# A change to a kernel

A Trainium2 kernel in Tile. Each change is traced through the code before it is run; then its result is given, and at the end why.

## The inputs

From the reference program:

~~~python
D_MODEL = 1024
BATCH = 1
SEQ = 1024
DEPTH = 2
CTX_LEN = 256
GRID_W = 64
N_EVEN = (DEPTH + 1) // 2
N_ODD = DEPTH // 2
RMS_EPS = 1e-6
NEG_INF = -1e30
MOD_INIT = 0.5
SSD_HEADS = 16
SSD_HEAD_DIM = 64
SSD_INNER = SSD_HEADS * SSD_HEAD_DIM
SSD_GROUPS = 2
SSD_STATE = 128
SSD_CONV_W = 3
SSD_CHUNK = 128
DT_MIN = 0.001
DT_MAX = 0.1
SSD_GN = SSD_GROUPS * SSD_STATE
NA_HEADS = 16
NA_HEAD_DIM = 64
NA_INNER = NA_HEADS * NA_HEAD_DIM
NA_WIN_R = 8
NA_WIN_C = 16
NA_QBLOCK = 16
NA_KCOLS = 2 * NA_WIN_C
SC_INNER = D_MODEL
SC_CONV_W = 3
D_FF = 4 * D_MODEL
OFF_X = 0
OFF_B = OFF_X + SSD_INNER
OFF_DT = OFF_B + SSD_GN
OFF_K = OFF_DT + 2 * SSD_HEADS
OFF_V = OFF_K + NA_INNER
OFF_C = OFF_V + NA_INNER
OFF_Z = OFF_C + SSD_GN
OFF_Q = OFF_Z + SSD_INNER
IN0_COLS = OFF_Q + NA_INNER
CONV0_CH = SSD_INNER + 2 * SSD_GN
kernel_name = "hybrid_ssd_natten_shortconv_dit"
~~~

The reference program's inputs, by name, type and shape:

~~~text
x: float32 [1, 1024, 1024]
c: float32 [1, 1024]
ctx: float32 [1, 256, 1024]
c_ctx: float32 [1024]
mod_w: float32 [2, 1024, 6144]
mod_b: float32 [2, 6144]
norm_mix_w: float32 [2, 1024]
norm_mlp_w: float32 [2, 1024]
mlp_w1: float32 [2, 1024, 4096]
mlp_w2: float32 [2, 4096, 1024]
ssdna_in_w: float32 [1, 1024, 5664]
ssdna_conv_w: float32 [1, 3, 1536]
ssdna_conv_b: float32 [1, 1536]
ssd_dt_bias: float32 [1, 2, 16]
ssd_a_log: float32 [1, 2, 16]
ssd_d: float32 [1, 16]
ssd_norm_w: float32 [1, 1024]
na_rpb: float32 [1, 16, 15, 31]
ssdna_out_w: float32 [1, 2048, 1024]
sc_in_w: float32 [1, 1024, 3072]
sc_conv_w: float32 [1, 3, 1024]
sc_out_w: float32 [1, 1024, 1024]
final_norm_w: float32 [1024]
~~~

## The kernel

This version passes the check below. Parts that the changes do not touch are left out, as marked.

~~~python
from contextlib import ExitStack
import numpy as np
import concourse.bass as bass
import concourse.tile as tile
from concourse import mybir
F32 = mybir.dt.float32
F32R = mybir.dt.float32r
AF = mybir.ActivationFunctionType
OP = mybir.AluOpType
PSUM = bass.MemoryType.PSUM
DRAM = bass.MemoryType.DRAM
D = 1024
S = 1024
NCTX = 256
T = S + NCTX
EPS = 1e-6
BIG = 1e30
NCH = 10
_VEC = {}
_n = 0
for _name, _w in (("c", 8), ("cctx", 8), ("modb", 96), ("nmix", 16), ("nmlp", 16), ("nfin", 8),
                  ("nssd", 8), ("dskip", 8), ("cw0", 12), ("cw1", 12), ("cw2", 12), ("cb", 12),
# ... lines 23 to 25 left out
NVEC = _n
OFF_B, OFF_DT, OFF_K = 1024, 1280, 1312
OFF_V, OFF_C, OFF_Z, OFF_Q = 2336, 3360, 3616, 4640
IN_BLOCKS = ([i * 128 for i in range(10)] + [OFF_C, OFF_C + 128, OFF_DT]
             + [OFF_Z + i * 128 for i in range(8)] + [OFF_Q + i * 128 for i in range(8)]
             + [OFF_K + i * 128 for i in range(8)] + [OFF_V + i * 128 for i in range(8)])
BLK_X, BLK_B, BLK_C, BLK_DT, BLK_Z, BLK_Q, BLK_K, BLK_V = 0, 8, 10, 12, 13, 21, 29, 37
def body(nc, tc, a, out, dump=None):
    ctx = ExitStack()
    sbuf = lambda name, bufs=1, stack=None: (stack or ctx).enter_context(
        tc.tile_pool(name=name, bufs=bufs, reuse_waits="tile"))
    psum = lambda name, bufs, stack: stack.enter_context(
        tc.tile_pool(name=name, bufs=bufs, space=PSUM, reuse_waits="tile"))
    cp = sbuf("consts")
    dp = ctx.enter_context(tc.tile_pool(name="scratch", bufs=1, space=DRAM))
    vec = cp.tile([128, NVEC], F32, name="vec")
    nc.sync.dma_start(vec, a["vecs"])
    rows = cp.tile([128, 64], F32, name="rows")
    tri = cp.tile([128, 2, 128], F32, name="tri")
    ident = cp.tile([128, 128], F32, name="ident")
    ones = cp.tile([128, 128], F32, name="ones")
    nc.vector.memset(ones, 1.0)
    neghalf = cp.tile([128, 4], F32, name="neghalf")
    nc.vector.memset(neghalf, -0.5)
    V = lambda name, i: vec[:, _VEC[name][0] + i:_VEC[name][0] + i + 1]
    VS = lambda name: vec[:, _VEC[name][0]:_VEC[name][1]]
    modv = cp.tile([128, 96], F32, name="modv")
    MV = lambda l, i, k: modv[:, l * 48 + i * 8 + k:l * 48 + i * 8 + k + 1]
    MVS = lambda l, i: modv[:, l * 48 + i * 8:l * 48 + i * 8 + 8]
    s1v = cp.tile([128, 48], F32, name="s1v")
    modc = cp.tile([128, 16], F32, name="modc")
    sc = cp.tile([128, 2, 8], F32, name="sc")
    def split(hi, lo, src):
        nc.scalar.copy(hi, src)
        nc.vector.tensor_sub(lo, src, hi.bitcast(F32))
    class Weights:
        def __init__(self, pool, srcs, wf, wh):
            self.pool, self.srcs, self.wf, self.wh = pool, srcs, wf, wh
            self.ready, self.n = [], 0
        def prefetch(self, n):
            while len(self.ready) < n and self.n < len(self.srcs):
                wf = self.pool.tile([128, 4, 128], F32, name="wf", bufs=self.wf)
                nc.sync.dma_start(wf, self.srcs[self.n])
                h = self.pool.tile([128, 4, 128], F32R, name="wh", bufs=self.wh)
                l = self.pool.tile([128, 4, 128], F32R, name="wl", bufs=self.wh)
                split(h, l, wf)
                self.ready.append((h, l))
                self.n += 1
        def take(self, n):
            self.prefetch(n)
            got, self.ready = self.ready[:n], self.ready[n:]
            return got
    halves = lambda src, kb: [src[:, i * 4:i * 4 + 4] for i in range(kb // 4)]
    def gemm(ps, ws, xs):
        n = len(xs)
        for k in range(n):
            wh, wl = ws[k // 4]
            wh, wl = wh[:, k % 4], wl[:, k % 4]
            xh, xl = xs[k]
            nc.tensor.matmul(ps, wh, xh, start=k == 0, stop=False)
            nc.tensor.matmul(ps, wh, xl, start=False, stop=False)
            nc.tensor.matmul(ps, wl, xh, start=False, stop=k == n - 1)
    def rstd_bcast(pool, alloc, acc, n):
        nt = n // 128
        p1 = alloc()
        for t in range(nt):
            nc.tensor.matmul(p1[:, t:t + 1], acc[:, t * 128:t * 128 + 128], ones[:, 0:1], start=True, stop=True)
        ms = pool.tile([128, 4], F32, name="ms", bufs=2)
        nc.vector.tensor_scalar(ms[:, :nt], p1[:, :nt], 1.0 / D, EPS, op0=OP.mult, op1=OP.add)
        r = pool.tile([128, 4], F32, name="rs", bufs=2)
        nc.gpsimd.tensor_tensor(r[:, :nt], ms[:, :nt], neghalf[:, :nt], op=OP.pow)
        t1 = pool.tile([128, 4], F32, name="nt", bufs=2)
        nc.vector.tensor_mul(t1[:, :nt], r[:, :nt], r[:, :nt])
        nc.vector.tensor_mul(t1[:, :nt], t1[:, :nt], ms[:, :nt])
        nc.vector.tensor_scalar(t1[:, :nt], t1[:, :nt], -0.5, 1.5, op0=OP.mult, op1=OP.add)
        nc.vector.tensor_mul(r[:, :nt], r[:, :nt], t1[:, :nt])
        pb = alloc()
        for t in range(nt):
            dg = pool.tile([128, 128], F32, name="dg", bufs=2)
            nc.vector.tensor_scalar(dg, ident, r[:, t:t + 1], None, op0=OP.mult)
            nc.tensor.matmul(pb[:, t * 128:t * 128 + 128], ones, dg, start=True, stop=True)
        return pb
    def sumsq(pool, acc, k, src, n):
        if k == 0:
            nc.scalar.activation(acc, src, AF.Square)
        else:
            sq = pool.tile([128, 512], F32, name="xr", bufs=3)
            nc.scalar.activation(sq[:, :n], src, AF.Square)
            nc.vector.tensor_add(acc, acc, sq[:, :n])
    def norm_apply(pool, src, pb, s1, sh, hi, lo, n):
        xr = pool.tile([128, 512], F32, name="xr", bufs=3)
        nc.vector.tensor_mul(xr[:, :n], src, pb[:, :n])
        nc.scalar.activation(xr[:, :n], xr[:, :n], AF.Identity, bias=sh, scale=s1)
        split(hi, lo, xr[:, :n])
    def mod_cols(pool, alloc, l, c0, w=256):
        mw = pool.tile([128, 8, w], F32, name="mw", bufs=1)
        nc.sync.dma_start(mw, a["mod_w"][l].rearrange("(k p) c -> p k c", p=128)[:, :, c0:c0 + w])
        acc = pool.tile([128, w], F32, name="macc", bufs=1)
        nc.vector.tensor_scalar(acc, mw[:, 0], sc[:, 0, 0:1], None, op0=OP.mult)
        for k in range(1, 8):
            nc.vector.scalar_tensor_tensor(acc, mw[:, k], sc[:, 0, k:k + 1], acc, op0=OP.mult, op1=OP.add)
        p = alloc()
        n = w // 128
        for b in range(n):
            nc.tensor.matmul(p[:, b:b + 1], acc[:, b * 128:b * 128 + 128], ones[:, 0:1], start=True, stop=True)
        o = l * 48 + c0 // 128
        nc.vector.tensor_add(modv[:, o:o + n], p[:, :n], VS("modb")[:, o:o + n])
    def scale1(dst, scale, w):
        nc.vector.scalar_tensor_tensor(dst, scale, 1.0, w, op0=OP.add, op1=OP.mult)
    th_ = cp.tile([128, 2, 8], F32, name="th0")
    cc = vec[:, 0:16].rearrange("p (s k) -> p s k", s=2)
    nc.scalar.activation(th_, cc, AF.Tanh, scale=0.5)
    nc.vector.scalar_tensor_tensor(sc, th_, 1.0, cc, op0=OP.add, op1=OP.mult)
    nc.vector.tensor_scalar(sc, sc, 0.5, None, op0=OP.mult)
    hconv = cp.tile([128, 48], F32, name="hconv")
    nc.vector.tensor_scalar(hconv, vec[:, _VEC["cw0"][0]:_VEC["cb"][1]], 0.5, None, op0=OP.mult)
    L0 = ExitStack()
    blocks = [(BLK_DT, 3), (BLK_B, 3), (BLK_B + 1, 3), (BLK_C, 2), (BLK_C + 1, 2)]
# ... lines 144 to 146 left out
    W = Weights(sbuf("w0", 1, L0), [h for b, _ in blocks for h in halves(a["in_w"][b], 8)], 2, 3)
    blocks = iter(blocks)
    hp = sbuf("h0", 1, L0)
    hh = [hp.tile([128, T], F32R, name=f"hh{k}") for k in range(8)]
    hl = [hp.tile([128, T], F32R, name=f"hl{k}") for k in range(8)]
    pst = ExitStack()
    pp = psum("ps", 1, pst)
    G = lambda: pp.tile([128, 512], F32, name="g", tag="g", bufs=4)
    R = lambda shape=(128, 512): pp.tile(list(shape), F32, name="r", tag="r", bufs=4)
    with ExitStack() as st:
        sp = sbuf("start", 1, st)
        xt = [sp.tile([128, 8, 512], F32, name=f"x{t}") for t in range(2)]
        xc = sp.tile([128, 8, 256], F32, name="xc")
        xin = a["xT"].rearrange("(k p) s -> p k s", p=128)
        mwin = a["mod_w"][0].rearrange("(k p) (i c) -> p k i c", p=128, c=1024)
        mws = []
        def load_mod(k):
            mw = sp.tile([128, 8, 2, 128], F32, name="mw0", bufs=4)
            for i in range(2):
                nc.sync.dma_start(mw[:, :, i], mwin[:, :, i, k * 128:k * 128 + 128])
            mws.append(mw)
        nc.sync.dma_start(xt[0], xin[:, :, 0:512])
        nc.sync.dma_start(ident, a["ident"])
        load_mod(0)
        nc.sync.dma_start(xt[1], xin[:, :, 512:1024])
        load_mod(1)
        nc.sync.dma_start(xc, a["ctxT"].rearrange("(k p) s -> p k s", p=128))
        for k in range(2, 8):
            load_mod(k)
        nc.sync.dma_start(rows, a["rows"])
        nc.sync.dma_start(tri, a["tri"])
        segs = [(xt[0], 0, 512), (xt[1], 512, 512), (xc, 1024, 256)]
        rbs = []
        for x, o, n in segs:
            acc = sp.tile([128, 512], F32, name="acc", bufs=2)
            for k in range(8):
                sumsq(sp, acc[:, :n], k, x[:, k], n)
            pb = rstd_bcast(sp, R, acc, n)
            rb = sp.tile([128, 512], F32, name="rb", bufs=3)
            nc.scalar.copy(rb[:, :n], pb[:, :n])
            rbs.append(rb)
        mb = VS("modb")
        for k in range(8):
            p = R()
            for i in range(2):
                for kk in range(8):
                    nc.tensor.matmul(p[:, i * 2:i * 2 + 2], mws[k][:, kk, i], sc[:, :, kk], start=kk == 0, stop=kk == 7)
            pv = p[:, 0:4].rearrange("p (i s) -> p s i", s=2)
            mk = mb[:, k:16:8]
            nc.vector.tensor_add(modv[:, k:16:8], pv[:, 0], mk)
            nc.vector.tensor_add(modc[:, k:16:8], pv[:, 1], mk)
            scale1(s1v[:, k:k + 1], MV(0, 1, k), V("nmix", k))
            scale1(s1v[:, 8 + k:9 + k], modc[:, 8 + k:9 + k], V("nmix", k))
            for (x, o, n), rb in zip(segs, rbs):
                if o < 1024:
                    s1, sh = s1v[:, k:k + 1], MV(0, 0, k)
                else:
                    s1, sh = s1v[:, 8 + k:9 + k], modc[:, k:k + 1]
                norm_apply(sp, x[:, k], rb, s1, sh, hh[k][:, o:o + n], hl[k][:, o:o + n], n)
    SEG = ((0, 512), (512, 512), (1024, 256))
    perm = lambda t, i: t[:, 0:1024].rearrange("p (r b c) -> p b r c", r=16, b=8)[:, 4 * i:4 * i + 4]
    def in_block(b, permuted=False):
        blk, nseg = next(blocks)
        assert blk == b
        ws = W.take(2)
        for i in range(nseg):
            o, n = SEG[i]
            ps = G()
            if permuted and i < 2:
                xs = [(perm(hh[k], i), perm(hl[k], i)) for k in range(8)]
            else:
                xs = [(hh[k][:, o:o + n], hl[k][:, o:o + n]) for k in range(8)]
            if i == nseg - 1:
                W.prefetch(1)
            gemm(ps[:, :n], ws, xs)
            if i == nseg - 1:
                W.prefetch(2)
            yield i, o, n, ps
    xtok = dp.tile([NCH, 128, 1024], F32, name="xtok")
    xTs = dp.tile([8, 128, 1024], F32, name="xTs")
    sz = dp.tile([8, 128, 1024], F32, name="sz")
    yoff = dp.tile([8, 128, 1024], F32, name="yoff")
    yssd = dp.tile([8, 128, 1024], F32, name="yssd")
    yna = dp.tile([8, 128, 1024], F32, name="yna")
    qd = dp.tile([2, 8, 128, S], F32, name="qd")
    kd = dp.tile([2, 8, 128, T], F32, name="kd")
    vd = dp.tile([8, 128, NCH, 2, 128], F32, name="vd")
    aTd = dp.tile([32, 1024], F32, name="aTd")
    eaTd = dp.tile([32, 1024], F32, name="eaTd")
    ep = sbuf("evict", 1, L0)
    with ExitStack() as st:
        EV = lambda dtype=F32: ep.tile([128, 512], dtype, name="ev", bufs=4)
        bp = sbuf("ssd", 1, st)
        BT = [bp.tile([128, T], F32, name=f"BT{g}") for g in range(2)]
        CT = [bp.tile([128, S], F32, name=f"CT{g}") for g in range(2)]
        btok = bp.tile([128, NCH, 256], F32, name="btok")
        dt = bp.tile([128, 2, NCH, 16], F32, name="dt")
        acu = bp.tile([128, 2, NCH, 16], F32, name="acu")
        wj = bp.tile([128, 2, NCH, 16], F32, name="wj")
        dec = bp.tile([128, 2, NCH, 16], F32, name="dec")
        s2 = ExitStack()
        dtp = sbuf("steps", 1, s2)
        vp = sbuf("conv", 1, s2)
        def conv_gemm(b, u):
            for col in (0, 1025, 1026, 1283):
                nc.gpsimd.memset(u[:, col:col + 1], 0.0)
            for i, o, n, ps in in_block(b):
                nc.scalar.copy(u[:, o + 1 + 2 * (i == 2):][:, :n], ps[:, :n])
        def conv(u, j, outs):
            w = 1282 if len(outs) == 2 else 1024
            t = vp.tile([128, 1282], F32, name="ct", bufs=2)
            nc.scalar.activation(t[:, :w], u[:, 1:1 + w], AF.Identity, bias=hconv[:, 36 + j:37 + j],
                                 scale=hconv[:, 12 + j:13 + j])
            nc.vector.scalar_tensor_tensor(t[:, :w], u[:, 0:w], hconv[:, j:j + 1], t[:, :w], op0=OP.mult, op1=OP.add)
            nc.vector.scalar_tensor_tensor(t[:, :w], u[:, 2:2 + w], hconv[:, 24 + j:25 + j], t[:, :w],
                                           op0=OP.mult, op1=OP.add)
            nc.scalar.activation(u[:, :w], t[:, :w], AF.Tanh)
            for dst, o in zip(outs, (0, 1026)):
                n = dst.shape[-1]
                nc.vector.scalar_tensor_tensor(dst, u[:, o:o + n], 1.0, t[:, o:o + n], op0=OP.add, op1=OP.mult)
        def to_tok(dst, src):
            for c0 in (0, 4, 8):
                n = min(4, NCH - c0)
                p = R((128, 4, 128))
                for c in range(n):
                    nc.tensor.transpose(p[:, c], src[:, (c0 + c) * 128:(c0 + c) * 128 + 128], ident)
                nc.scalar.copy(dst[:, c0:c0 + n], p[:, :n])
        def filler():
            for j in range(8):
                for i, o, n, ps in in_block(BLK_Z + j):
                    zt, tz = EV(), EV()
                    nc.scalar.activation(tz, ps, AF.Tanh, scale=0.5)
                    nc.scalar.activation(zt, ps, AF.Copy, scale=0.5)
                    nc.vector.scalar_tensor_tensor(zt, tz, 1.0, zt, op0=OP.add, op1=OP.mult)
                    nc.sync.dma_start(sz[j][:, o:o + n], zt)
                    yield
            for j in range(8):
                for i, o, n, ps in in_block(BLK_Q + j, True):
                    qh, ql = EV(F32R), EV(F32R)
                    nc.scalar.activation(qh, ps, AF.Copy, scale=-0.125)
                    nc.vector.scalar_tensor_tensor(ql, ps, -0.125, qh.bitcast(F32), op0=OP.mult, op1=OP.subtract)
                    nc.sync.dma_start(qd[0, j][:, o:o + n], qh.bitcast(F32))
                    nc.sync.dma_start(qd[1, j][:, o:o + n], ql.bitcast(F32))
                    yield
                for i, o, n, ps in in_block(BLK_K + j, True):
                    kh, kl = EV(F32R), EV(F32R)
                    split(kh[:, :n], kl[:, :n], ps[:, :n])
                    nc.sync.dma_start(kd[0, j][:, o:o + n], kh.bitcast(F32)[:, :n])
                    nc.sync.dma_start(kd[1, j][:, o:o + n], kl.bitcast(F32)[:, :n])
                    yield
                for i, o, n, ps in in_block(BLK_V + j, True):
                    vT = EV()
                    nc.scalar.copy(vT[:, :n], ps[:, :n])
                    yield
                    p = R((128, 4, 128))
                    nb = n // 128
                    for c in range(nb):
                        nc.tensor.transpose(p[:, c], vT[:, c * 128:c * 128 + 128], ident)
                    for s in range(2):
                        vv = EV(F32R).rearrange("p (c e) -> p c e", c=4)
                        split(vv[:, :nb, 0:64], vv[:, :nb, 64:128], p[:, :nb, s * 64:s * 64 + 64])
                        nc.sync.dma_start(vd[j][:, o // 128:o // 128 + nb, s], vv.bitcast(F32)[:, :nb])
        def steps1():
# ... lines 310 to 312 left out
            v = dtp.tile([128, 2, NCH, 16], F32, name="sv")
# ... lines 314 to 316 left out
            z = dtp.tile([128, 2, NCH, 16], F32, name="szz")
            q = dtp.tile([128, 2, NCH, 16], F32, name="sq2")
# ... lines 319 to 329 left out
            nc.vector.tensor_scalar(v, v, 0.0, None, op0=OP.max)
            nc.vector.scalar_tensor_tensor(dt, q, 2.0, v, op0=OP.mult, op1=OP.add)
            ar = dtp.tile([128, 32], F32, name="ar")
            nc.scalar.activation(ar, rows[:, 32:64], AF.Exp)
            for d in range(2):
                nc.vector.scalar_tensor_tensor(e[:, d], dt[:, d], -1.0,
                                               ar[:, None, d * 16:d * 16 + 16].to_broadcast([128, NCH, 16]),
                                               op0=OP.mult, op1=OP.mult)
        def steps2():
            p = R((128, 2, NCH, 16))
            for d in range(2):
                nc.tensor.matmul(p[:, d], tri[:, d], e[:, d], start=True, stop=True)
            nc.vector.tensor_copy(acu, p)
            nc.vector.tensor_copy(acl, p[:, :, 0:8].rearrange("p d c h -> p c d h"))
            p = R((128, 2, NCH, 16))
            nc.tensor.matmul(p, ones, e, start=True, stop=True)
            nc.vector.tensor_sub(wj, p, acu)
            nc.scalar.activation(wj, wj, AF.Exp)
            nc.vector.tensor_mul(wj, wj, dt)
            nc.scalar.activation(dec, p, AF.Exp)
        def steps3():
            aT = dtp.tile([32, 8, 128], F32, name="aT")
            eaT = dtp.tile([32, 8, 128], F32, name="eaT")
            for hf in range(2):
                p = R((128, 4, 128))
                for c in range(4):
                    nc.tensor.transpose(p[0:32, c], acl[:, hf * 4 + c].rearrange("p d h -> p (d h)"), ident)
                nc.vector.tensor_copy(aT[:, hf * 4:hf * 4 + 4], p[0:32])
                nc.scalar.activation(eaT[:, hf * 4:hf * 4 + 4], p[0:32], AF.Exp)
            nc.sync.dma_start(aTd, aT)
            nc.sync.dma_start(eaTd, eaT)
        def b_tok(g):
            to_tok(btok[:, :, g * 128:g * 128 + 128], BT[g])
        def x_tok(j, xs):
            xk = vp.tile([128, NCH, 128], F32, name="xk", bufs=1)
            to_tok(xk, xs)
            nc.sync.dma_start(xtok.rearrange("c p d -> p c d")[:, :, j * 128:j * 128 + 128], xk)
        U = lambda: vp.tile([128, 1284], F32, name="u", bufs=2)
        dtT = dtp.tile([32, T], F32, name="dtT")
        e = dtp.tile([128, 2, NCH, 16], F32, name="se")
        acl = dtp.tile([128, 8, 2, 16], F32, name="acl")
        for i, o, n, ps in in_block(BLK_DT):
            nc.scalar.copy(dtT[:, o:o + n], ps[0:32, :n])
        late = steps1
        for g in range(2):
# ... lines 375 to 377 left out
            conv(u, 8 + g, [BT[g][:, 0:1024], BT[g][:, 1024:1280]])
            late = lambda g=g: b_tok(g)
        for g in range(2):
            u = U()
# ... lines 382 to 385 left out
        for j in range(8):
            u = U()
            conv_gemm(BLK_X + j, u)
            late()
            xs = vp.tile([128, T], F32, name="xs", bufs=2)
            conv(u, j, [xs[:, 0:1024], xs[:, 1024:1280]])
            nc.sync.dma_start(xTs[j], xs[:, 0:1024])
            late = lambda j=j, xs=xs: x_tok(j, xs)
            for q in range(2):
                mod_cols(vp, R, 0, 2048 + (j * 2 + q) * 256)
        fill = filler()
        more = lambda n: [next(fill, None) for _ in range(n)]
        more(2)
        late()
# ... lines 400 to 402 left out
        def eab(d, c):
            t = zp.tile([128, 8, 128], F32, name="ld", bufs=3)
            ap = eaTd[d * 16:d * 16 + 16, c * 128:c * 128 + 128].rearrange("(j s) i -> s j i", s=2)
            for s in range(2):
                nc.sync.dma_start(t[s * 64:s * 64 + 64], ap[s][None].to_broadcast([64, 8, 128]))
            return t
        def offdiag(H, d, c, y, ea):
            for g in range(2):
                p = R((128, 4, 128))
                for j in range(4):
                    nc.tensor.matmul(p[:, j], H[:, (g * 4 + j) * 128:(g * 4 + j) * 128 + 128],
                                     CT[g][:, c * 128:c * 128 + 128], start=True, stop=True)
                nc.vector.tensor_mul(y[:, g * 4:g * 4 + 4], p, ea[:, g * 4:g * 4 + 4])
        hv = lambda t: t.rearrange("p (h e) -> p h e", h=16)
        def advance(H, d, c, xk):
            xw = zp.tile([128, 1024], F32, name="xw", bufs=2)
            nc.gpsimd.tensor_tensor(hv(xw), hv(xk), wj[:, d, c, :, None].to_broadcast([128, 16, 64]), op=OP.mult)
            H2 = zp.tile([128, 1024], F32, name="H", bufs=2)
            if H is not None:
                nc.gpsimd.tensor_tensor(hv(H2), hv(H), dec[:, d, c, :, None].to_broadcast([128, 16, 64]), op=OP.mult)
            for g in range(2):
# ... lines 424 to 427 left out
                if H is None:
                    nc.scalar.copy(o, p)
                else:
                    nc.vector.tensor_add(o, o, p)
            return H2
        def load_tok(c):
            xk = zp.tile([128, 1024], F32, name="xk2", bufs=2)
            nc.sync.dma_start(xk, xtok[c])
            return xk
        H = None
        order = (9, 8, 7, 6, 5, 4, 3, 2, 1, 0)
        xk = load_tok(9)
        for c in order:
            H0 = H
            if c > 0:
                H = advance(H0, 1, c, xk)
                if c > 1:
                    xk = load_tok(c - 1)
            if c < 8:
                y = zp.tile([128, 8, 128], F32, name="y", bufs=2)
                offdiag(H0, 1, c, y, eab(1, c))
                nc.sync.dma_start(yoff[c], y)
            more(1 if c > 7 else 2)
        def decays(g, c, cb):
            M = []
            for d in range(2):
                t = zp.tile([128, 8, 128], F32, name="abc", bufs=3)
                r0 = d * 16 + g * 8
                nc.sync.dma_start(t, aTd[r0:r0 + 8, c * 128:c * 128 + 128][None].to_broadcast([128, 8, 128]))
                M.append(t)
                for h in range(8):
                    aj = acu[:, d, c, g * 8 + h:g * 8 + h + 1]
                    nc.vector.tensor_scalar(t[:, h], t[:, h], aj, aj, op0=OP.min, op1=OP.subtract)
                nc.scalar.activation(t, t, AF.Exp)
            for d in range(2):
                t = M[d]
                for h in range(8):
                    nc.vector.scalar_tensor_tensor(t[:, h], t[:, h], dt[:, d, c, g * 8 + h:g * 8 + h + 1],
                                                   cb[:, d, g], op0=OP.mult, op1=OP.mult)
            nc.gpsimd.tensor_tensor(M[0], M[0], M[1], op=OP.add)
            return M[0]
        def diag(g, M, xk, y):
            p = R((128, 4, 128))
            for j in range(4):
                for s in range(2):
                    h = g * 8 + j * 2 + s
                    nc.tensor.matmul(p[s * 64:s * 64 + 64, j], xk[:, h * 64:h * 64 + 64], M[:, j * 2 + s],
                                     start=True, stop=True)
            nc.vector.tensor_add(y[:, g * 4:g * 4 + 4], y[:, g * 4:g * 4 + 4], p)
        def finish(c, y):
            zc = zp.tile([128, 8, 128], F32, name="ld", bufs=3)
            nc.sync.dma_start(zc, sz.rearrange("j p s -> p j s")[:, :, c * 128:c * 128 + 128])
            nc.gpsimd.tensor_tensor(y, y, zc, op=OP.mult)
            sq = zp.tile([128, 8, 128], F32, name="xw", bufs=2)
            nc.scalar.activation(sq, y, AF.Square)
            acc = zp.tile([128, 128], F32, name="yacc", bufs=1)
            nc.vector.tensor_reduce(acc, sq.rearrange("p j i -> p i j"), axis=mybir.AxisListType.X, op=OP.add)
            yield
            pb = rstd_bcast(zp, R, acc, 128)
            for j in range(8):
                nc.vector.scalar_tensor_tensor(y[:, j], y[:, j], V("nssd", j), pb[:, :128],
                                               op0=OP.mult, op1=OP.mult)
            nc.sync.dma_start(yssd.rearrange("j p s -> p j s")[:, :, c * 128:c * 128 + 128], y)
            yield
        H = None
        fin = iter(())
        xk = load_tok(8)
        for c in (8, 9, 0, 1, 2, 3, 4, 5, 6, 7):
            H0, xk0 = H, xk
            if c != 7:
                H = advance(H0, 0, c, xk)
                xk = load_tok({8: 9, 9: 0}.get(c, c + 1))
            if c < 8:
                y = zp.tile([128, 8, 128], F32, name="y", bufs=2)
                offdiag(H0, 0, c, y, eab(0, c))
                pc = R((128, 2, 128))
                for g in range(2):
                    nc.tensor.matmul(pc[:, g], BT[g][:, c * 128:c * 128 + 128], CT[g][:, c * 128:c * 128 + 128],
                                     start=True, stop=True)
                cb = zp.tile([128, 2, 2, 128], F32, name="cb", bufs=1)
                for d in range(2):
                    nc.vector.tensor_mul(cb[:, d], pc, tri[:, None, d].to_broadcast([128, 2, 128]))
                M = decays(0, c, cb)
                next(fin, None)
                more(1)
                diag(0, M, xk0, y)
                yo = zp.tile([128, 8, 128], F32, name="ld", bufs=3)
                nc.sync.dma_start(yo, yoff[c])
                xc_ = zp.tile([128, 8, 128], F32, name="ld", bufs=3)
                nc.sync.dma_start(xc_, xTs.rearrange("j p s -> p j s")[:, :, c * 128:c * 128 + 128])
                nc.gpsimd.tensor_tensor(y, y, yo, op=OP.add)
                for j in range(8):
                    nc.vector.scalar_tensor_tensor(y[:, j], xc_[:, j], V("dskip", j), y[:, j], op0=OP.mult, op1=OP.add)
                M = decays(1, c, cb)
                more(1)
                diag(1, M, xk0, y)
                fin = finish(c, y)
                next(fin)
            more(1)
        next(fin)
        s3.close()
    pst.close()
    with ExitStack() as st:
        ap_ = sbuf("na", 1, st)
        pp = psum("psna", 1, st)
        G = R = lambda shape=(128, 512): pp.tile(list(shape), F32, name="g", tag="g", bufs=3)
        R2 = lambda: pp.tile([128, 8, 128], F32, name="r2", tag="r2", bufs=2)
        mask = ap_.tile([128, 2, 384], F32, name="mask")
        nc.sync.dma_start(mask, a["mask"])
        QL = ap_.tile([128, S], F32R, name="QL")
        biases = [(ap_.tile([128, 640], F32, name=f"bi{s}"), ap_.tile([128, 384], F32, name=f"be{s}"))
                  for s in range(2)]
        for bi, be in biases:
            nc.gpsimd.memset(bi[:, 384:640], 0.0)
        heads, outs = {}, {}
        def head(h):
# ... lines 544 to 546 left out
            q = ap_.tile([128, S], F32R, name="Q", bufs=2)
            for half in (own, oth):
                nc.sync.dma_start(q[half].bitcast(F32), qd[0, j][own])
            k = ap_.tile([128, T], F32R, name="K", bufs=2)
            nc.sync.dma_start(k[own].bitcast(F32), kd[0, j][own])
            nc.sync.dma_start(k[oth].bitcast(F32), kd[1, j][own])
            v = ap_.tile([128, NCH, 128], F32R, name="V", bufs=2)
# ... lines 554 to 559 left out
        def scores(h, b):
# ... lines 561 to 571 left out
            P = ap_.tile([128, 640], F32, name="P", bufs=3)
            mn = ap_.tile([128, 4], F32, name="mn", bufs=6)
# ... lines 574 to 586 left out
            return P, s0, s1
        def turn(b, P, s0, s1, PT):
            bq, w0 = b % 4, 384 - (s1 - s0) * 128
            pt = R2()
            for m in range(2):
                nc.tensor.transpose(pt[:, 4 + m], P[:, 384 + m * 128:512 + m * 128], ident)
            for sl in range(s0, s1):
                nc.tensor.transpose(pt[:, 3 - sl], P[:, w0 + (sl - s0) * 128:][:, :128], ident)
            for lo, hi in (((0, 2), (3, 5)) if b == 0 else ((3 - s1, 5),)):
                split(PT[0][:, lo:hi, bq], PT[1][:, lo:hi, bq], pt[:, 1 + lo:1 + hi])
        def values(h, hf, PT):
            j, s = h // 2, h % 2
            VV = heads[h][2]
            if s == 0 and hf == 0:
                outs[j] = ap_.tile([128, S], F32, name="yt", bufs=1)
            yt = outs[j]
            own, oth = slice(s * 64, s * 64 + 64), slice(64 - s * 64, 128 - s * 64)
            po = pp.tile([128, 512], F32, name="v", tag="v", bufs=1)
# ... lines 605 to 618 left out
            tmp = ap_.tile([128, 512], F32, name="tmp", bufs=1)
# ... lines 620 to 624 left out
        AHEAD = 2
# ... lines 626 to 628 left out
        for i in range(128 + AHEAD):
# ... lines 630 to 634 left out
            if k >= 0:
                h, b = k // 8, k % 8
                if b % 4 == 0:
                    PT = [ap_.tile([128, 5, 4, 128], F32R, name="PT", bufs=4) for _ in range(2)]
# ... lines 639 to 649 left out
        for _, v in late:
# ... lines 651 to 654 left out
    def mlp_srcs(l):
        for g in range(8):
            for f in range(4):
                srcs.extend(halves(a["mlp_w1"][l, g * 4 + f], 8))
            srcs.extend(a["mlp_w2"][l, g, b] for b in range(8))
# ... lines 660 to 666 left out
    W = Weights(sbuf("w1", 1, M0), srcs, 2, 4)
    xp = sbuf("x", 1, M0)
    np_ = sbuf("nrm", 1, M0)
    x = [[xp.tile([128, 512], F32, name=f"x{k}_{t}") for k in range(8)] for t in range(2)]
    pp = psum("ps2", 1, M0)
    G = lambda: pp.tile([128, 512], F32, name="g", tag="g", bufs=5)
    R = lambda shape=(128, 512): pp.tile(list(shape), F32, name="r", tag="r", bufs=3)
# ... lines 674 to 677 left out
    def resid(t, k, ps, gate, last):
        nc.vector.scalar_tensor_tensor(x[t][k], ps, gate, x[t][k], op0=OP.mult, op1=OP.add)
        if last:
            if k == 0:
                accs[t] = np_.tile([128, 512], F32, name="acc", bufs=2)
            sumsq(np_, accs[t], k, x[t][k], 512)
    def proj(kb, ys, gate, last, reload=False):
        order = [(b, t) for b in range(6) for t in range(2)] + [(6, 0), (7, 0), (6, 1), (7, 1)]
        ws, n = {}, kb // 4
        for b, t in order:
            if b not in ws or (reload and t == 1 and b > 5):
                ws[b] = W.take(n)
            ps = G()
            gemm(ps, ws[b], ys[t])
            if b < 6 and t == 1 or reload and b > 5 or (b, t) == (7, 1):
                W.prefetch(2)
            resid(t, b, ps, gate(b), last)
    with ExitStack() as st:
        yp = [sbuf(f"y{t}", 1, st) for t in range(2)]
        lp = sbuf("yl", 1, st)
        ys = [[], []]
        for t in range(2):
            for k in range(16):
                yf = lp.tile([128, 512], F32, name="yf", bufs=3)
                src = yssd if k < 8 else yna
                nc.sync.dma_start(yf, src[k % 8][:, t * 512:t * 512 + 512])
                yh = yp[t].tile([128, 512], F32R, name=f"yh{k}")
                yl = yp[t].tile([128, 512], F32R, name=f"yl{k}")
                split(yh, yl, yf)
                ys[t].append((yh, yl))
        proj(16, ys, lambda b: MV(0, 2, b), True, True)
    hp = sbuf("h", 1, M0)
    ap_ = sbuf("act", 1, M0)
    hs = [[(hp.tile([128, 512], F32R, name=f"hh{k}_{t}"), hp.tile([128, 512], F32R, name=f"hl{k}_{t}"))
           for k in range(8)] for t in range(2)]
    def norm(w, l, i, col):
        s1 = s1v[:, col:col + 8]
        scale1(s1, MVS(l, i + 1), w)
        for t in range(2):
            pb = rstd_bcast(np_, R, accs[t], 512)
            for k in range(8):
                norm_apply(np_, x[t][k], pb, s1[:, k:k + 1], MV(l, i, k), hs[t][k][0], hs[t][k][1], 512)
    def mlp(l, between):
        for g in range(8):
            aa = [[], []]
            for f in range(4):
                ws = W.take(2)
                for t in range(2):
                    ps = G()
                    gemm(ps, ws, hs[t])
                    r = tp.tile([128, 512], F32, name="relu", bufs=3)
                    nc.scalar.activation(r, ps, AF.Relu)
                    ah = ap_.tile([128, 512], F32R, name="ah", bufs=16)
                    al = ap_.tile([128, 512], F32R, name="al", bufs=16)
                    nc.scalar.activation(ah, r, AF.Square)
                    nc.vector.tensor_mul(r, r, r)
                    nc.vector.tensor_sub(al, r, ah.bitcast(F32))
                    aa[t].append((ah, al))
            proj(4, aa, lambda b: MV(l, 5, b), g == 7)
            between(g)
    norm(VS("nmlp")[:, 0:8], 0, 3, 16)
    def fill(g):
        for q in range(6):
            mod_cols(tp, R, 1, (g * 6 + q) * 128, 128)
    with ExitStack() as st:
        tp = sbuf("tmp0", 1, st)
        mlp(0, fill)
    norm(VS("nmix")[:, 8:16], 1, 0, 24)
    ys = [[], []]
    with ExitStack() as st:
        tp = sbuf("tmp1", 1, st)
        for j in range(8):
            C = tp.tile([128, 1024], F32, name="C", bufs=1)
            u = tp.tile([128, 1026], F32, name="u", bufs=1)
            t3 = tp.tile([128, 1024], F32, name="t3", bufs=1)
            for col in (0, 1025):
                nc.gpsimd.memset(u[:, col:col + 1], 0.0)
            for kind, blk in enumerate((8 + j, 16 + j, j)):
                ws = W.take(2)
                for t in range(2):
# ... lines 758 to 761 left out
                    if kind == 0:
                        nc.scalar.copy(C[:, o:o + 512], ps)
                    elif kind == 1:
                        nc.vector.tensor_mul(u[:, 1 + o:513 + o], ps, C[:, o:o + 512])
                    else:
                        nc.scalar.activation(tt, u[:, 1 + o:513 + o], AF.Copy, scale=V("sw1", j))
                        nc.vector.scalar_tensor_tensor(tt, u[:, o:o + 512], V("sw0", j), tt, op0=OP.mult, op1=OP.add)
                        nc.vector.scalar_tensor_tensor(tt, u[:, 2 + o:514 + o], V("sw2", j), tt,
                                                       op0=OP.mult, op1=OP.add)
                        nc.vector.tensor_mul(tt, tt, ps)
                        ah = ap_.tile([128, 512], F32R, name="ah", bufs=16)
                        al = ap_.tile([128, 512], F32R, name="al", bufs=16)
                        split(ah, al, tt)
                        ys[t].append((ah, al))
    proj(8, ys, lambda b: MV(1, 2, b), True)
    norm(VS("nmlp")[:, 8:16], 1, 3, 32)
    tp = sbuf("tmp2", 1, M0)
    mlp(1, lambda g: None)
    for t in range(2):
        pb = rstd_bcast(np_, R, accs[t], 512)
        for k in range(8):
            o = tp.tile([128, 512], F32, name="relu", bufs=3)
            nc.vector.scalar_tensor_tensor(o, x[t][k], V("nfin", k), pb, op0=OP.mult, op1=OP.mult)
            nc.sync.dma_start(out[k * 128:k * 128 + 128, t * 512:t * 512 + 512], o)
    if dump:
# ... lines 787 to 789 left out
def _blocks(w, kb):
    k, n = w.shape
    return np.ascontiguousarray(w.reshape(kb, 128, n // 128, 128).transpose(2, 1, 0, 3))
def layout(x, c, ctx, c_ctx, mod_w, mod_b, norm_mix_w, norm_mlp_w, mlp_w1, mlp_w2, ssdna_in_w, ssdna_conv_w,
           ssdna_conv_b, ssd_dt_bias, ssd_a_log, ssd_d, ssd_norm_w, na_rpb, ssdna_out_w, sc_in_w, sc_conv_w,
           sc_out_w, final_norm_w):
    cols = lambda v: np.asarray(v).reshape(-1, 128).T
    ch = np.r_[0:1280, 1280:1536]
    vecs = [cols(c[0]), cols(c_ctx), cols(mod_b.reshape(-1)), cols(norm_mix_w), cols(norm_mlp_w), cols(final_norm_w),
            cols(ssd_norm_w[0]), cols(np.repeat(ssd_d[0], 64))]
    vecs += [cols(ssdna_conv_w[0, t][ch]) for t in range(3)] + [cols(ssdna_conv_b[0][ch])]
    vecs += [cols(sc_conv_w[0, t]) for t in range(3)]
    inw = np.asarray(ssdna_in_w[0])
# ... lines 803 to 813 left out
    tri = np.stack([i[:, None] <= i[None], i[:, None] >= i[None]], 1).astype(np.float32)
# ... lines 815 to 824 left out
def kernel(**inputs):
    import concourse.bacc as _bacc
    from concourse.bass_utils import run_bass_kernel_spmd as _run
    arrs = layout(**{k: np.asarray(v) for k, v in inputs.items()})
    nc = _bacc.Bacc("TRN2", target_bir_lowering=False, num_devices=1)
    aps = {n: nc.dram_tensor("in_" + n, v.shape, mybir.dt.from_np(v.dtype), kind="ExternalInput").ap()
           for n, v in arrs.items()}
    out = nc.dram_tensor("out_T", (D, S), F32, kind="ExternalOutput").ap()
    with tile.TileContext(nc) as tc:
        body(nc, tc, aps, out)
    r = _run(nc, [{"in_" + n: v for n, v in arrs.items()}], core_ids=[0])
    return np.ascontiguousarray(r.results[0]["out_T"].T)[None]
~~~

## The check

Each version is built for the chip and then run in the instruction-level simulator with its race detector on. The run must end, and the outputs must be finite and agree with the reference within bounds. A version can fail by a data race, a semaphore race, a deadlock, NaN or inf, wrong values, a read of memory that it has not written, or a refusal by the build. The simulator fills memory that was never written with NaN and refuses most reads of bytes that still belong to an earlier tile. Tile gives a tile its slot at its first write; tiles of one tag take their slots in the order in which the code first writes them, while other ready work may be reordered; a deadlock over slots is found when the kernel is built. The race detector takes semaphore waits and drains, with what follows from them, as order. Queue order serves between TensorE's matmuls and transposes, except in the row-tile case below; on another engine it does not order a compute instruction's write after an earlier compute instruction's read, whatever the distance. It also counts as data races, when nothing orders them, two engines on one PSUM bank and 32-partition quadrant, reads included; two matmuls from different row tiles of one tiling mode into one bank and quadrant; and two Pool instructions in which different Q7 cores both read or both write the same 16 partitions, the cores being counted from each operand's start partition. A wait on an engine's compute instruction covers its earlier compute instructions. Most reads of SBUF or PSUM bytes last written under another tensor's name are refused, padding included.

## Change 1, to the kernel above

~~~diff
--- before.py
+++ after.py
@@ -105,31 +105,39 @@
             nc.vector.tensor_scalar(dg, ident, r[:, t:t + 1], None, op0=OP.mult)
             nc.tensor.matmul(pb[:, t * 128:t * 128 + 128], ones, dg, start=True, stop=True)
         return pb
-    def sumsq(pool, acc, k, src, n):
+    def sumsq(pool, acc, k, src, n, eng=nc.vector):
         if k == 0:
             nc.scalar.activation(acc, src, AF.Square)
         else:
             sq = pool.tile([128, 512], F32, name="xr", bufs=3)
             nc.scalar.activation(sq[:, :n], src, AF.Square)
-            nc.vector.tensor_add(acc, acc, sq[:, :n])
+            eng.tensor_tensor(acc, acc, sq[:, :n], op=OP.add)
     def norm_apply(pool, src, pb, s1, sh, hi, lo, n):
         xr = pool.tile([128, 512], F32, name="xr", bufs=3)
         nc.vector.tensor_mul(xr[:, :n], src, pb[:, :n])
         nc.scalar.activation(xr[:, :n], xr[:, :n], AF.Identity, bias=sh, scale=s1)
         split(hi, lo, xr[:, :n])
-    def mod_cols(pool, alloc, l, c0, w=256):
-        mw = pool.tile([128, 8, w], F32, name="mw", bufs=1)
-        nc.sync.dma_start(mw, a["mod_w"][l].rearrange("(k p) c -> p k c", p=128)[:, :, c0:c0 + w])
-        acc = pool.tile([128, w], F32, name="macc", bufs=1)
-        nc.vector.tensor_scalar(acc, mw[:, 0], sc[:, 0, 0:1], None, op0=OP.mult)
-        for k in range(1, 8):
-            nc.vector.scalar_tensor_tensor(acc, mw[:, k], sc[:, 0, k:k + 1], acc, op0=OP.mult, op1=OP.add)
-        p = alloc()
+    def mod_cols(pool, alloc, l, cols, w):
+        def load(c0):
+            mw = pool.tile([128, 8, w], F32, name="mw", bufs=1)
+            nc.sync.dma_start(mw, a["mod_w"][l].rearrange("(k p) c -> p k c", p=128)[:, :, c0:c0 + w])
+            return mw
         n = w // 128
-        for b in range(n):
-            nc.tensor.matmul(p[:, b:b + 1], acc[:, b * 128:b * 128 + 128], ones[:, 0:1], start=True, stop=True)
-        o = l * 48 + c0 // 128
-        nc.vector.tensor_add(modv[:, o:o + n], p[:, :n], VS("modb")[:, o:o + n])
+        mw = load(cols[0])
+        yield
+        for c0 in cols:
+            acc = pool.tile([128, w], F32, name="macc", bufs=1)
+            nc.vector.tensor_scalar(acc, mw[:, 0], sc[:, 0, 0:1], None, op0=OP.mult)
+            for k in range(1, 8):
+                nc.vector.scalar_tensor_tensor(acc, mw[:, k], sc[:, 0, k:k + 1], acc, op0=OP.mult, op1=OP.add)
+            if c0 != cols[-1]:
+                mw = load(c0 + w)
+            yield
+            p = alloc()
+            for b in range(n):
+                nc.tensor.matmul(p[:, b:b + 1], acc[:, b * 128:b * 128 + 128], ones[:, 0:1], start=True, stop=True)
+            o = l * 48 + c0 // 128
+            nc.vector.tensor_add(modv[:, o:o + n], p[:, :n], VS("modb")[:, o:o + n])
     def scale1(dst, scale, w):
         nc.vector.scalar_tensor_tensor(dst, scale, 1.0, w, op0=OP.add, op1=OP.mult)
     th_ = cp.tile([128, 2, 8], F32, name="th0")
@@ -167,26 +175,22 @@
             mws.append(mw)
         nc.sync.dma_start(xt[0], xin[:, :, 0:512])
         nc.sync.dma_start(ident, a["ident"])
-        load_mod(0)
+        for k in range(3):
+            load_mod(k)
         nc.sync.dma_start(xt[1], xin[:, :, 512:1024])
-        load_mod(1)
-        nc.sync.dma_start(xc, a["ctxT"].rearrange("(k p) s -> p k s", p=128))
-        for k in range(2, 8):
-            load_mod(k)
-        nc.sync.dma_start(rows, a["rows"])
-        nc.sync.dma_start(tri, a["tri"])
+        load_mod(3)
         segs = [(xt[0], 0, 512), (xt[1], 512, 512), (xc, 1024, 256)]
-        rbs = []
-        for x, o, n in segs:
+        mb = VS("modb")
+        rbs = {}
+        def stats(i):
+            x, o, n = segs[i]
             acc = sp.tile([128, 512], F32, name="acc", bufs=2)
             for k in range(8):
-                sumsq(sp, acc[:, :n], k, x[:, k], n)
+                sumsq(sp, acc[:, :n], k, x[:, k], n, nc.gpsimd)
             pb = rstd_bcast(sp, R, acc, n)
-            rb = sp.tile([128, 512], F32, name="rb", bufs=3)
-            nc.scalar.copy(rb[:, :n], pb[:, :n])
-            rbs.append(rb)
-        mb = VS("modb")
-        for k in range(8):
+            rbs[i] = sp.tile([128, 512], F32, name="rb", bufs=3)
+            nc.scalar.copy(rbs[i][:, :n], pb[:, :n])
+        def mod0(k):
             p = R()
             for i in range(2):
                 for kk in range(8):
@@ -197,12 +201,33 @@
             nc.vector.tensor_add(modc[:, k:16:8], pv[:, 1], mk)
             scale1(s1v[:, k:k + 1], MV(0, 1, k), V("nmix", k))
             scale1(s1v[:, 8 + k:9 + k], modc[:, 8 + k:9 + k], V("nmix", k))
-            for (x, o, n), rb in zip(segs, rbs):
-                if o < 1024:
-                    s1, sh = s1v[:, k:k + 1], MV(0, 0, k)
-                else:
-                    s1, sh = s1v[:, 8 + k:9 + k], modc[:, k:k + 1]
-                norm_apply(sp, x[:, k], rb, s1, sh, hh[k][:, o:o + n], hl[k][:, o:o + n], n)
+        def apply(i, k):
+            x, o, n = segs[i]
+            if i < 2:
+                s1, sh = s1v[:, k:k + 1], MV(0, 0, k)
+            else:
+                s1, sh = s1v[:, 8 + k:9 + k], modc[:, k:k + 1]
+            norm_apply(sp, x[:, k], rbs[i], s1, sh, hh[k][:, o:o + n], hl[k][:, o:o + n], n)
+        stats(0)
+        for k in range(8):
+            mod0(k)
+            if 4 <= k + 4 < 8:
+                load_mod(k + 4)
+            if k == 3:
+                nc.sync.dma_start(xc, a["ctxT"].rearrange("(k p) s -> p k s", p=128))
+                nc.sync.dma_start(rows, a["rows"])
+                nc.sync.dma_start(tri, a["tri"])
+                W.prefetch(1)
+            apply(0, k)
+            if k == 2:
+                stats(1)
+                for m in range(2):
+                    apply(1, m)
+            if k >= 2:
+                apply(1, k)
+        stats(2)
+        for k in range(8):
+            apply(2, k)
     SEG = ((0, 512), (512, 512), (1024, 256))
     perm = lambda t, i: t[:, 0:1024].rearrange("p (r b c) -> p b r c", r=16, b=8)[:, 4 * i:4 * i + 4]
     def in_block(b, permuted=False):
@@ -364,6 +389,8 @@
             xk = vp.tile([128, NCH, 128], F32, name="xk", bufs=1)
             to_tok(xk, xs)
             nc.sync.dma_start(xtok.rearrange("c p d -> p c d")[:, :, j * 128:j * 128 + 128], xk)
+        mods = mod_cols(vp, R, 0, range(2048, 6144, 256), 256)
+        next(mods)
         U = lambda: vp.tile([128, 1284], F32, name="u", bufs=2)
         dtT = dtp.tile([32, T], F32, name="dtT")
         e = dtp.tile([128, 2, NCH, 16], F32, name="se")
@@ -389,10 +416,15 @@
             late()
             xs = vp.tile([128, T], F32, name="xs", bufs=2)
             conv(u, j, [xs[:, 0:1024], xs[:, 1024:1280]])
-            nc.sync.dma_start(xTs[j], xs[:, 0:1024])
+            for i in range(2):
+                xd = EV()
+                nc.scalar.activation(xd, xs[:, i * 512:i * 512 + 512], AF.Copy, scale=V("dskip", j))
+                nc.sync.dma_start(xTs[j][:, i * 512:i * 512 + 512], xd)
             late = lambda j=j, xs=xs: x_tok(j, xs)
-            for q in range(2):
-                mod_cols(vp, R, 0, 2048 + (j * 2 + q) * 256)
+            next(mods, None)
+            next(mods, None)
+        for _ in mods:
+            pass
         fill = filler()
         more = lambda n: [next(fill, None) for _ in range(n)]
         more(2)
@@ -448,6 +480,7 @@
                 offdiag(H0, 1, c, y, eab(1, c))
                 nc.sync.dma_start(yoff[c], y)
             more(1 if c > 7 else 2)
+        ON_ACT = ((0, 0), (0, 1), (1, 0))
         def decays(g, c, cb):
             M = []
             for d in range(2):
@@ -457,8 +490,11 @@
                 M.append(t)
                 for h in range(8):
                     aj = acu[:, d, c, g * 8 + h:g * 8 + h + 1]
-                    nc.vector.tensor_scalar(t[:, h], t[:, h], aj, aj, op0=OP.min, op1=OP.subtract)
-                nc.scalar.activation(t, t, AF.Exp)
+                    if (g, d) in ON_ACT:
+                        nc.scalar.activation(t[:, h], t[:, h], AF.Relu, bias=aj, scale=-1.0)
+                    else:
+                        nc.vector.tensor_scalar(t[:, h], t[:, h], aj, aj, op0=OP.min, op1=OP.subtract)
+                nc.scalar.activation(t, t, AF.Exp, scale=-1.0 if (g, d) in ON_ACT else 1.0)
             for d in range(2):
                 t = M[d]
                 for h in range(8):
@@ -484,9 +520,7 @@
             nc.vector.tensor_reduce(acc, sq.rearrange("p j i -> p i j"), axis=mybir.AxisListType.X, op=OP.add)
             yield
             pb = rstd_bcast(zp, R, acc, 128)
-            for j in range(8):
-                nc.vector.scalar_tensor_tensor(y[:, j], y[:, j], V("nssd", j), pb[:, :128],
-                                               op0=OP.mult, op1=OP.mult)
+            nc.vector.tensor_mul(y, y, pb[:, None, :128].to_broadcast([128, 8, 128]))
             nc.sync.dma_start(yssd.rearrange("j p s -> p j s")[:, :, c * 128:c * 128 + 128], y)
             yield
         H = None
@@ -516,8 +550,7 @@
                 xc_ = zp.tile([128, 8, 128], F32, name="ld", bufs=3)
                 nc.sync.dma_start(xc_, xTs.rearrange("j p s -> p j s")[:, :, c * 128:c * 128 + 128])
                 nc.gpsimd.tensor_tensor(y, y, yo, op=OP.add)
-                for j in range(8):
-                    nc.vector.scalar_tensor_tensor(y[:, j], xc_[:, j], V("dskip", j), y[:, j], op0=OP.mult, op1=OP.add)
+                nc.gpsimd.tensor_tensor(y, y, xc_, op=OP.add)
                 M = decays(1, c, cb)
                 more(1)
                 diag(1, M, xk0, y)
@@ -703,7 +736,12 @@
                 nc.sync.dma_start(yf, src[k % 8][:, t * 512:t * 512 + 512])
                 yh = yp[t].tile([128, 512], F32R, name=f"yh{k}")
                 yl = yp[t].tile([128, 512], F32R, name=f"yl{k}")
-                split(yh, yl, yf)
+                if k < 8:
+                    nc.scalar.activation(yh, yf, AF.Copy, scale=V("nssd", k))
+                    nc.vector.scalar_tensor_tensor(yl, yf, V("nssd", k), yh.bitcast(F32),
+                                                   op0=OP.mult, op1=OP.subtract)
+                else:
+                    split(yh, yl, yf)
                 ys[t].append((yh, yl))
         proj(16, ys, lambda b: MV(0, 2, b), True, True)
     hp = sbuf("h", 1, M0)
@@ -733,15 +771,16 @@
                     nc.vector.tensor_mul(r, r, r)
                     nc.vector.tensor_sub(al, r, ah.bitcast(F32))
                     aa[t].append((ah, al))
+                between()
+                between()
             proj(4, aa, lambda b: MV(l, 5, b), g == 7)
-            between(g)
     norm(VS("nmlp")[:, 0:8], 0, 3, 16)
-    def fill(g):
-        for q in range(6):
-            mod_cols(tp, R, 1, (g * 6 + q) * 128, 128)
     with ExitStack() as st:
         tp = sbuf("tmp0", 1, st)
-        mlp(0, fill)
+        mods = mod_cols(tp, R, 1, range(0, 6144, 128), 128)
+        mlp(0, lambda: next(mods, None))
+        for _ in mods:
+            pass
     norm(VS("nmix")[:, 8:16], 1, 0, 24)
     ys = [[], []]
     with ExitStack() as st:
@@ -776,7 +815,7 @@
     proj(8, ys, lambda b: MV(1, 2, b), True)
     norm(VS("nmlp")[:, 8:16], 1, 3, 32)
     tp = sbuf("tmp2", 1, M0)
-    mlp(1, lambda g: None)
+    mlp(1, lambda: None)
     for t in range(2):
         pb = rstd_bcast(np_, R, accs[t], 512)
         for k in range(8):
~~~

### Trace

**1. Hunks in order.**
- `sumsq` gains `eng`; its add becomes `eng.tensor_tensor(acc, acc, sq[:, :n], op=OP.add)` (tags `acc`, `xr`).
- `mod_cols` becomes a generator over `cols` with one load ahead (tags `mw`, `macc`, one slot each; one `r` PSUM tile per trip; `modv`).
- The start section is reordered: `stats`, `mod0`, `apply`, loads (`mw0` 4 slots, `rb` 3, `acc` 2), plus `W.prefetch(1)`.
- `mods` is opened before `dtT` is filled.
- The x loop stores `dskip`-scaled halves through `ev` into `xTs`, steps `mods` twice, then drains it.
- `decays` moves three of four (g, d) cases to ScalarE.
- `finish` multiplies by a broadcast `pb`; the skip term becomes a Pool add.
- `nssd` moves into the `yh`/`yl` split.
- `mlp` calls `between()` eight times per g; layer 1's modulation runs through `mods`.

**2. `sumsq` on Pool.** `stats` passes `nc.gpsimd`; `resid` keeps `nc.vector`. `acc` is written by ScalarE at k=0, then Pool reads and rewrites `acc` and reads `sq`. All are SBUF F32, so the Trainium skill's PSUM page, which bars GpSimd from PSUM, is not touched. Could different Q7 cores meet on the same partitions? Every operand starts at partition 0, so each core stays on its own 16 partitions. The cross-engine steps (ScalarE square, Pool add, TensorE read of `acc`) are dependencies on tiles, which Tile turns into waits.

**3. `mod_cols`, layer 0.** `cols = range(2048, 6144, 256)` has 16 entries, last 5888. The first `next` loads 2048. The second computes `macc` from it, loads 2304, and yields. The third does two matmuls and adds into `modv[:, 16:18]`, then computes `macc` for 2304.
- `mw` slot: the reload is written after eight DVE reads of the old tile, so it waits for them and no cycle arises.
- `macc` slot: trip 2's first write follows trip 1's matmuls in code, so no cycle arises.
- Middle trip c0=4096: `o = 32`, columns 32:34.
- Last: c0=5888 equals `cols[-1]`, no load; after its yield the matmuls fill 46:48.

Eight j trips give 16 `next` calls, hence 16 `macc` computations; the last matmul is left to `for _ in mods: pass`, which precedes `filler` and the later closing of pools. All 32 columns are written before `MV(0, 2, b)` is read.

**4. Start: loads and slots.** Before the loop: `xt[0]`, `ident`, mw0 0–2, `xt[1]`, mw0 3. That fills four slots. At k=0, `mod0(0)` reads `mws[0]` and then `load_mod(4)` refills the slot; k=3 loads 7; k=4 gives 8 and stops. Can the sync queue stall on itself? `load_mod(4)` waits for `mod0(0)`, which needs only `sc`, mw0 0 and an `r` slot; `stats(0)` uses two of four `r` slots and needs only `xt[0]` and `ident`, both earlier. `xc` is traced behind `load_mod(7)`, which needs `mod0(3)`; nothing through k=3 needs `xc`. Stats(1), at k=2, needs `xt[1]`, queued before any blocked load. No cycle.

**5. Start: coverage.** `apply(0, k)` runs for all k. At k=2, `stats(1)` then `apply(1,0)`, `apply(1,1)`, and then `apply(1,2)`; k=3..7 follow. `apply(2, k)` runs for all eight after `stats(2)`. So every `hh`/`hl` region at 0, 512 and 1024 is written. `s1v[:, k]`, `s1v[:, 8+k]`, `modv` and `modc` columns come from `mod0(k)`, always earlier; `apply(1,0)` at k=2 uses columns from k=0. `rb` has three slots for three uses; the third `acc` waits for the first's matmul reads, already written in code. `xr` with three slots serves both `sumsq` and `norm_apply`; each use is consumed before the next allocation in code.

**6. `W.prefetch(1)` and early load.** W exists before the start section. It fills one `wf` and one `wh`/`wl` pair; `take(2)` for BLK_DT then prefetches just one more, in the same source order. `next(mods)` traces an `mw` load ahead of that second `wf`. The `mw` bytes may overlay closed start tiles; its wait covers work ending at `apply(2, 7)`, which depends on `xc`, queued earlier, and on no later weight. Is `rows` or `tri` read before its DMA? Both are issued at k=3, and the printed readers are in the steps and scan code.

**7. `xTs` stores.** `xd = EV()` is one of four `ev` slots, written by Copy with `scale=V("dskip", j)`, then stored; i=0 covers 0:512, i=1 covers 512:1024. `filler`, which holds `vT` across a yield, starts only after the loop, so these uses cannot interleave with that hold. `x_tok` still takes unscaled `xs`, so `xtok` is unaffected. The only printed reader of `xTs` is `xc_`, now simply added. Partition p of block j carries its `dskip` column in both forms, so the value agrees.

**8. `decays`.** Old exponent: min(t, aj) − aj = min(t − aj, 0). New: Relu(−t + aj) = max(aj − t, 0), then Exp with scale −1, giving exp(min(t − aj, 0)). For (1,1) the DVE form keeps scale 1.0. The same test picks both branches. `aj` is `[128,1]` F32, valid as an ACTIVATE bias; the eight in-place writes cover all of `t` before the Exp. Exponents are never positive, so no inf.

**9. `finish` and `nssd`.** `tensor_mul(y, y, pb[...])` has one SBUF and one PSUM input. The skill's PSUM page allows at most one PSUM tensor input for VectorE, and this has one. `rstd_bcast(..., 128)` writes `pb[:, 0:128]`, exactly the columns broadcast. Is the norm weight lost? `acc` is formed from unweighted squares in both versions; `yssd[k]` later meets `V("nssd", k)`, the same per-partition column. `yh` is the rounded product, `yl` the product minus `yh`, like the split used for q. Branch k<8 is precisely the `yssd` source; `yna` keeps `split`.

**10. Pool skip add.** `y += yo`, then `y += xc_`, all SBUF, partitions from 0. The following `diag(1)` reads `y` on VectorE, a tracked dependency. The `ld` order is unchanged: `yo`, `xc_`.

**11. Layer 1.** `range(0, 6144, 128)` has 48 columns; the generator needs one load call, 48 computations and one final resume, 50 in all. `mlp(0)` makes 8·4·2 = 64 calls, and `next(mods, None)` tolerates exhaustion. `p[:, 0:1]` goes to `modv` 48..95. `norm(VS("nmix")[:, 8:16], 1, 0, 24)` follows. `R` there is the three-slot `ps2` tag; each `p` is consumed at once. `tp` is passed when `mods` is made, inside its stack. `mlp(1, lambda: None)` matches the new no-argument call.

**12. Space and left-out code.** No new tag or larger tile appears: `mw` stays 8 KiB in `vp` and 4 KiB in `tmp0`, so no sum is needed. Lines 375–377, 382–385 and 400–402 are left out; nothing printed makes them read a changed name.

**13. Weighing.** No fault stands after the steps above. The riskiest new access is the one-slot `mw` reload ahead of its use, closed by `mw = load(c0 + w)` standing after the eight reads of the old tile; next is `xc` traced behind `load_mod(7)`, closed by `stats(2)` coming last. The residual doubt is in unseen scheduling. The forecast is a pass.

Verdict before the run: it passes the check (chance of passing: 88 in 100).

### Result

The version passed the check.

## Why change 1 passed

A near version produced NaN or inf:

~~~text
NonfiniteError: dt.float32@abc_3535_set:[[1024, 128], [1, 128]]_acted has 1431 nonfinite elements, 8.734130859375%
~~~

From that version to this one:

~~~diff
--- before.py
+++ after.py
@@ -269,5 +269,4 @@
         acu = bp.tile([128, 2, NCH, 16], F32, name="acu")
         wj = bp.tile([128, 2, NCH, 16], F32, name="wj")
-        nb = bp.tile([128, 2, 8, 16], F32, name="nb")
         dec = bp.tile([128, 2, NCH, 16], F32, name="dec")
         s2 = ExitStack()
@@ -374,6 +373,4 @@
             nc.vector.tensor_mul(wj, wj, dt)
             nc.scalar.activation(dec, p, AF.Exp)
-            nc.scalar.activation(nb, dt[:, :, 0:8], AF.Ln)
-            nc.vector.tensor_sub(nb, nb, acu[:, :, 0:8])
         def steps3():
             aT = dtp.tile([32, 8, 128], F32, name="aT")
@@ -484,4 +481,5 @@
                 nc.sync.dma_start(yoff[c], y)
             more(1 if c > 7 else 2)
+        ON_ACT = ((0, 0), (0, 1), (1, 0))
         def decays(g, c, cb):
             M = []
@@ -491,16 +489,16 @@
                 nc.sync.dma_start(t, aTd[r0:r0 + 8, c * 128:c * 128 + 128][None].to_broadcast([128, 8, 128]))
                 M.append(t)
-                col = slice(g * 8, g * 8 + 8)
-                if d == 0:
-                    for h in range(8):
-                        nc.scalar.activation(t[:, h], t[:, h], AF.Exp, bias=nb[:, d, c, g * 8 + h:g * 8 + h + 1])
-                else:
-                    nc.gpsimd.tensor_tensor(t, t, nb[:, d, c, col, None].to_broadcast([128, 8, 128]), op=OP.add)
-                    nc.scalar.activation(t, t, AF.Exp)
+                for h in range(8):
+                    aj = acu[:, d, c, g * 8 + h:g * 8 + h + 1]
+                    if (g, d) in ON_ACT:
+                        nc.scalar.activation(t[:, h], t[:, h], AF.Relu, bias=aj, scale=-1.0)
+                    else:
+                        nc.vector.tensor_scalar(t[:, h], t[:, h], aj, aj, op0=OP.min, op1=OP.subtract)
+                nc.scalar.activation(t, t, AF.Exp, scale=-1.0 if (g, d) in ON_ACT else 1.0)
             for d in range(2):
                 t = M[d]
                 for h in range(8):
                     nc.vector.scalar_tensor_tensor(t[:, h], t[:, h], dt[:, d, c, g * 8 + h:g * 8 + h + 1],
-                                                   cb[:, d, g], op0=OP.min, op1=OP.mult)
+                                                   cb[:, d, g], op0=OP.mult, op1=OP.mult)
             nc.gpsimd.tensor_tensor(M[0], M[0], M[1], op=OP.add)
             return M[0]
~~~

The place most likely to break is the exponent in `decays`. `e` is `dt` times minus `ar`, an Exp, so in direction 0 the cumulative sums fall along the chunk. Before `cb`, which carries `tri`, masks them, entries with i before j have a positive difference a_i − a_j, and Exp of a large one overflows.

The passing code bounds the exponent first. On ScalarE, `AF.Relu, bias=aj, scale=-1.0` gives max(a_j − a_i, 0), and Exp takes `scale=-1.0`. On VectorE, `op0=OP.min, op1=OP.subtract` gives min(a_i, a_j) − a_j. Neither exponent can be positive, so every Exp lies in 0 to 1.

The near version ran `AF.Exp, bias=nb[...]` per head, with `nb` = ln dt − a_j, and clamped only afterwards with `op0=OP.min` against `dt`. Its message shows an activation result of 128 by 128 elements at row step 1024, the shape of one `t[:, h]` in a `[128, 8, 128]` tile, and its name, `abc_3535`, carries the name of that tile in `decays`. Only the d = 0 branch runs an activation on one `t[:, h]`; the d = 1 branch runs Exp on the whole tile. 1431 of 16384 is 8.734 percent, and less than half of the tile is masked. The later `min` would have made inf finite again, but the checker stops at nonfinite values on the way, a rule from the message and the check. Whether the chip's final output would have been hurt is not run.

The trace in hindsight. Step 8 decides the numeric risk: "Exponents are never positive, so no inf" is right for both branches, and the near version's message shows what happens without that bound. Step 13 named the one-slot `mw` reload and the late `xc` load as riskiest; both closures hold in the printed code, and the pass agrees with them in the simulator. The recounts stand: 16 calls for 16 `macc` trips, 50 resumes against 64 calls plus the drain, columns 16 to 47 and 48 to 95. The pass settles the doubt about scheduling and slots that step 13 left open. Step 12 rested partly on lines left out, as it said.

To carry over. When a masked exponential is rewritten or moved to another engine, check that the exponent is bounded before the Exp on the masked entries as well, because a clamp after it does not keep inf from appearing on the way.
